# A change to a kernel

A Trainium2 kernel in raw Bass. Each change is traced through the code before it is run; then its result is given, and at the end why.

## The inputs

From the reference program:

~~~python
D_MODEL = 1024
BATCH = 1
SEQ = 256
DEPTH = 2
CONV_CH = 512
CONV_K = 3
GLA_HEADS = 4
GLA_DK = 64
GLA_DV = 128
GLA_KW = GLA_HEADS * GLA_DK
GLA_VW = GLA_HEADS * GLA_DV
GLA_RANK = 16
GLA_TAU = 16.0
GLA_CHUNK = 64
N_BRANCH = 2
IN_SIZES = (CONV_CH, CONV_CH, CONV_CH, GLA_KW, GLA_KW, GLA_VW, GLA_VW, GLA_RANK, D_MODEL, D_MODEL)
IN_COLS = 3 * CONV_CH + 2 * GLA_KW + 2 * GLA_VW + GLA_RANK + 2 * D_MODEL
D_FF = 2816
N_EXPERTS = 8
TOP_K = 2
D_FF_EXPERT = 3584
N_DENSE = (DEPTH + 1) // 2
N_MOE = DEPTH // 2
EPS = 1e-6
kernel_name = "hybrid_conv_gla_moe_block"
_drawn_inputs = setup_inputs
def setup_inputs(seed: int = 0) -> dict:
    key = jax.random.key(seed)
    ks = jax.random.split(key, 24)
    f32 = jnp.float32
    def nrm(k, shape, fan_in):
        return jax.random.normal(k, shape, f32) * (fan_in ** -0.5)
    def gain(k, shape):
        return 1.0 + 0.02 * jax.random.normal(k, shape, f32)
    return {
        "x": jax.random.normal(ks[0], (BATCH, SEQ, D_MODEL), f32),
        "ln1_g": gain(ks[1], (DEPTH, D_MODEL)),
        "w_in": nrm(ks[2], (DEPTH, D_MODEL, IN_COLS), D_MODEL),
        "w_a2": nrm(ks[3], (DEPTH, GLA_RANK, GLA_KW), GLA_RANK),
        "b_a": 0.1 * jax.random.normal(ks[4], (DEPTH, GLA_KW), f32),
        "conv_w": nrm(ks[5], (DEPTH, CONV_K, CONV_CH), CONV_K),
        "gla_norm_g": gain(ks[6], (DEPTH, GLA_DV)),
        "w_branch": nrm(ks[7], (DEPTH, N_BRANCH, CONV_CH, D_MODEL), CONV_CH),
        "w_out": nrm(ks[8], (DEPTH, D_MODEL, D_MODEL), D_MODEL),
        "ln2_g": gain(ks[9], (DEPTH, D_MODEL)),
        "ffn_w_gate": nrm(ks[10], (N_DENSE, D_MODEL, D_FF), D_MODEL),
        "ffn_w_up": nrm(ks[11], (N_DENSE, D_MODEL, D_FF), D_MODEL),
        "ffn_w_down": nrm(ks[12], (N_DENSE, D_FF, D_MODEL), D_FF),
        "w_router": nrm(ks[13], (N_MOE, D_MODEL, N_EXPERTS), D_MODEL),
        "moe_w_gate": nrm(ks[14], (N_MOE, N_EXPERTS, D_MODEL, D_FF_EXPERT), D_MODEL),
        "moe_w_up": nrm(ks[15], (N_MOE, N_EXPERTS, D_MODEL, D_FF_EXPERT), D_MODEL),
        "moe_w_down": nrm(ks[16], (N_MOE, N_EXPERTS, D_FF_EXPERT, D_MODEL), D_FF_EXPERT),
        "final_g": gain(ks[17], (D_MODEL,)),
    }
def setup_inputs(seed=0):
    import zlib
    import numpy as np
    out = dict(_drawn_inputs(seed))
    spreads = {}
    factors = {}
    for name, (base, spread) in spreads.items():
        noise = np.random.default_rng([zlib.crc32(name.encode()), seed]).standard_normal(out[name].shape)
        drawn = base * np.exp(spread * noise) if base else spread * noise
        out[name] = __import__('jax').numpy.asarray(drawn.astype(out[name].dtype))
    for name, factor in factors.items():
        out[name] = (out[name] * factor).astype(out[name].dtype)
    return out
~~~

## The kernel

This version passes the check below. Parts that the changes do not touch are left out, as marked.

~~~python
from contextlib import ExitStack
import numpy as np
import concourse.bass as bass
from concourse import mybir
F32 = mybir.dt.float32
F32R = mybir.dt.float32r
I32 = mybir.dt.int32
F16 = mybir.dt.float16
BF16 = mybir.dt.bfloat16
ALU = mybir.AluOpType
ACT = mybir.ActivationFunctionType
AX = mybir.AxisListType
P = 128
D = 1024
SEQ = 256
TB = SEQ // P
KT = D // P
# ... lines 18 to 23 left out
DV = 128
# ... lines 25 to 29 left out
L = 64
NCH = SEQ // L
FF = 2816
# ... lines 33 to 39 left out
PIECE = CHUNK // 2
R = 6
# ... lines 42 to 64 left out
STEPS = FF // 256
FFN_PIECES = 6 * STEPS
# ... lines 67 to 80 left out
SLOTS = 96
GROUPS = SLOTS // 32
# ... lines 83 to 86 left out
Y_BANK = [6, 7, 0]
SCAT_BANK = [[1, 2, 3, 4], [5, 6, 0, 7]]
QUARTERS = 4
QW = D // QUARTERS
MIX_BASE = [0, MIX_PIECES + FFN_PIECES]
FFN_BASE = MIX_PIECES
# ... lines 93 to 134 left out
def trunk(nc, x_d, ln1_d, w_in_d, w_al_d, w_a2_d, small_d, gla_g_d, w_br_d, w_out_d, ln2_d, fg_d, fu_d, fd_d,
          w_r_d, eg_d, eu_d, ed_d, fin_d, const_d, out_d):
    with ExitStack() as ctx:
        def sb(name, shape, dt=F32):
            return ctx.enter_context(nc.sbuf_tensor(name, shape, dt))
        def sem(name):
            return ctx.enter_context(nc.semaphore(name))
        banks = ctx.enter_context(nc.psum_tensor("banks", [P, 8, 512], F32))
        bank = [banks[:, n, :] for n in range(8)]
        WORK = 16904
        mem = sb("mem", [P, R * CHUNK + WORK])
        def raw(slot, first=0, size=CHUNK):
            if isinstance(slot, int):
                return mem[:, slot * CHUNK + first:slot * CHUNK + first + size]
            return mem[:, bass.ds(slot * CHUNK + first, size)]
        w_hi = sb("w_hi", [P, H, PIECE], F32R)
        w_lo = sb("w_lo", [P, H, PIECE], F32R)
# ... lines 152 to 159 stand in the diff
        fh_hi, fh_lo = (area[:, n * 1024:(n + 1) * 1024].rearrange("p (s k t) -> p s k t", s=2, k=2) for n in (0, 1))
        perm_t = area[:, 1536:2304]
        KEYS = MAX_ITEMS + 1
        LATE = WORK_SLOTS * CHUNK + 768 + ESTEPS * GROUPS * BLOCKS * 32
        KEY_AT = LATE + SEQ // 2
        FETCH_AT = KEY_AT + KEYS * SEQ // 2
        hn_rows = nc.dram_tensor("hn_rows", (SEQ * QUARTERS, QW), F32, kind="Internal").ap()
        y_rows = nc.dram_tensor("y_rows", (LAST * SLOTS, D), F32, kind="Internal").ap()
        key_cols = nc.dram_tensor("key_cols", (KEYS, SEQ), F16, kind="Internal").ap()
        y_out, y_back = gain[:, 0:GROUPS * QW], area[:, 4608:4608 + D].bitcast(F32)
        al_both = area[:, 4096:4096 + DEPTH * KT * 2 * RANK].rearrange("p (l k r) -> p l k r", l=DEPTH, k=KT)
        zeros = sb("zeros", [P, P], F32R)
        wr_raw = sb("wr_raw", [P, KT * NE + KT])
        wr_gain = sb("wr_gain", [P, KT, NE])
        tri_b, ones_b, mask_b = sb("tri_b", [P, P], BF16), sb("ones_b", [P, P], BF16), sb("mask_b", [P, TB, NE], BF16)
        own_b, own_beats = sb("own_b", [P, TB], BF16), sb("own_beats", [P, TB, NE + 1])
# ... lines 176 to 197 left out
        al_raw = carve(3072, DEPTH, KT, RANK)
        one_row = carve(3072 + DEPTH * KT * RANK, P)[0:1, :]
        al = carve(10248, SEQ)
        KEPT = WORK - 4096
        assert KEPT >= max(R * CHUNK, 12808)
        hn = carve(KEPT, TB, D)
        gate = carve(KEPT, 2, KT, SEQ)
        sg = carve(KEPT + 2048, 512)
        hf = carve(KEPT + 2560, 2, 512)
# ... lines 207 to 232 left out
        wa2 = sb("wa2", [2 * RANK, DEPTH, KW])
        glag = sb("glag", [P, DEPTH, DV])
        ss = sb("ss", [P, 2 * TB])
        ms = sb("ms", [P, TB])
        rs = sb("rs", [P, TB])
        oss = sb("oss", [P, TB, HEADS])
        ors = sb("ors", [P, TB, HEADS])
        keys = sb("keys", [P, TB, MAX_ITEMS + 1])
        gates = sb("gates", [P, TB, MAX_ITEMS + 1])
        items = sb("items", [P, 1 + MAX_ITEMS], I32)
        pick_row = sb("pick_row", [P, TOPK, TB], I32)
        pick_gate = sb("pick_gate", [P, TOPK, TB])
        ident = const[:, K_ID:K_ID + P]
        minus_half = sb("minus_half", [P, HEADS])
        first_in, half_made = [sem("first_in0"), sem("first_in1")], sem("half_made")
        params_in = sem("params_in")
        ident_cleared, ident_made, mix_in = sem("ident_cleared"), sem("ident_made"), sem("mix_in")
        x_in = [sem("x_in0"), sem("x_in1")]
        gain_in, gain_spread = sem("gain_in"), sem("gain_spread")
        al_in, al_hi, al_lo, al_full = (sem(n) for n in ("al_in", "al_hi", "al_lo", "al_full"))
        raw_in = [sem(f"raw_in{n}") for n in range(R)]
        moe_in = [sem(f"moe_in{n}") for n in range(RING)]
        half_used = sem("half_used")
        hi_done, lo_done, piece_used = sem("hi_done"), sem("lo_done"), sem("piece_used")
        turned = sem("turned")
        y_full = sem("y_full")
        x_new = sem("x_new")
        sq_done, hn_done = sem("sq_done"), sem("hn_done")
        sq_own = sem("sq_own")
        sq_half, ms_done, rs_done, oms_done, ors_done = (
            sem(n) for n in ("sq_half", "ms_done", "rs_done", "oms_done", "ors_done"))
        th_done, tl_done = sem("th_done"), sem("tl_done")
        dve_step, act_step, pool_step = sem("dve_step"), sem("act_step"), sem("pool_step")
        al_done, z_full, z_read, abs_done, log_done, b_done = (sem(n) for n in (
            "al_done", "z_full", "z_read", "abs_done", "log_done", "b_done"))
        q_done, k_done, v_done, xc_done, silu_done, gate_done, gs_done = (sem(n) for n in (
            "q_done", "k_done", "v_done", "xc_done", "silu_done", "gate_done", "gs_done"))
        eb_done, expo_done, exp_done, qk_done, kd_made, qi_done = (sem(n) for n in (
            "eb_done", "expo_done", "exp_done", "qk_done", "kd_made", "qi_done"))
        kdt_full, kdt_done, inc_full, st_done, sc_full, sc_done, o_full, o_sq, yb_done = (sem(n) for n in (
            "kdt_full", "kdt_done", "inc_full", "st_done", "sc_full", "sc_done", "o_full", "o_sq", "yb_done"))
        o_part = sem("o_part")
        gc_done, pa_done, pb_done = sem("gc_done"), sem("pa_done"), sem("pb_done")
        ya_made, ya_h, ya_l, yt_h, yt_l, mg_made, mg_h, mg_l = (sem(n) for n in (
            "ya_made", "ya_h", "ya_l", "yt_h", "yt_l", "mg_made", "mg_h", "mg_l"))
# ... lines 278 to 283 stand in the diff
        rank_read, counts_read = sem("rank_read"), sem("counts_read")
        perm_done, gather_full, ex_part, ex_done, pt_done = (sem(n) for n in (
            "perm_done", "gather_full", "ex_part", "ex_done", "pt_done"))
        keys_turned, keys_copied = sem("keys_turned"), sem("keys_copied")
        first_logits, last_low, own_scaled, logits_kept = (sem(n) for n in (
            "first_logits", "last_low", "own_scaled", "logits_kept"))
        hn_out, keys_out, keys_in, rows_sum, rows_done, fetch_in = (sem(n) for n in (
            "hn_out", "keys_out", "keys_in", "rows_sum", "rows_done", "fetch_in"))
        esg_done, ehf_done, eh_done = (sem(n) for n in ("esg_done", "ehf_done", "eh_done"))
        y_read, y_stored, picks_done, y_fetched, y_added = (sem(n) for n in (
            "y_read", "y_stored", "picks_done", "y_fetched", "y_added"))
        ey_even, ey_odd, scat_full, scat_done = (sem(n) for n in (
            "ey_even", "ey_odd", "scat_full", "scat_done"))
        stored = sem("stored")
        def turns(ap, parts=2):
            return ap.rearrange("p (b a) -> p a b", b=parts)
        def unturned(ap, blocks=1):
            return ap.rearrange("p (m a b) -> p m b a", m=blocks, b=2)
# ... lines 302 to 307 stand in the diff
            return ap.rearrange("p m (b a) -> p m b a", b=2)
        def later(ap, size):
            return ap.rearrange("p (n s m) -> p n s m", s=2, m=size)[:, :, 1, :]
        def unit_read(l, name):
            kind, n = (name, 0) if name in ("alow", "q", "k") else (name[:2], int(name[2:]))
            if name in ("alow", "q", "k"):
# ... lines 314 to 325 left out
        def _(sp):
            def load(c, src, wait=None):
# ... lines 328 to 331 left out
                dst = raw(c % R).rearrange("p (k n) -> p k n", k=src.shape[1])
                sp.dma_start(dst, src).then_inc(raw_in[c % R], 16)
            def rows(w, k0, nk, c0, ncol):
                return w[k0 * P:(k0 + nk) * P, c0:c0 + ncol].rearrange("(k p) n -> p k n", p=P)
            def load_gain(n, src):
                sp.wait_ge(hn_done, 4 * n)
                sp.dma_start(gain[:, :], src.partition_broadcast(P)).then_inc(gain_in, 16)
            sp.dma_start(gain[0:1, :], ln1_d[0:1, :]).then_inc(gain_in, 16)
            sp.dma_start(x[:, 0, :], x_d[0, 0:P, :]).then_inc(x_in[0], 16)
            def unit_rows(l, n):
# ... lines 342 to 344 left out
                return rows(w_in_d[l], 0, KT, col, 256)
            for part, landed in ((0, first_in[0]), (1, raw_in[0]), (2, first_in[1]), (3, raw_in[1])):
                dst = raw(part // 2, part % 2 * PIECE, PIECE).rearrange("p (k n) -> p k n", k=2)
                sp.dma_start(dst, rows(w_in_d[0], 2 * part, 2, C_V, 512)).then_inc(landed, 16)
# ... lines 349 to 382 left out
            def load_item(i, e, free):
                def put(n, size, src):
                    free(n)
                    slot = place(i, n)[0]
                    sp.dma_start(ring_slot(slot, size), src).then_inc(moe_in[slot], 16)
# ... lines 388 to 421 left out
            for n in range(2 * TB):
                t, cols = n // 2, slice(512 * (n % 2), 512 * (n % 2) + 512)
                sp.wait_ge(hn_done, 4 * 4 + n + 1)
                sp.dma_start(out_d[0, t * P:(t + 1) * P, cols], hn[:, t, cols]).then_inc(stored, 16)
            sp.wait_ge(stored, 16 * 2 * TB)
        @block.scalar
        def _(act):
# ... lines 429 to 434 left out
            def split(q, turn=None, used=None):
# ... lines 436 to 440 left out
                if used is not None:
                    act.wait_ge(piece_used, used)
                elif q >= H:
                    act.wait_ge(piece_used, q - H + 1)
                src = raw(c % R, q % 2 * PIECE, PIECE)
                nc.scalar.copy(w_hi[:, q % H, :], src).then_inc(hi_done, 1)
            def until(q):
                while cur[0] < min(q, MOE_BASE):
                    n = cur[0]
                    split(n)
                    cur[0] += 1
# ... lines 452 to 454 left out
            def norm_squares(n, parts, done=0):
                for p in parts:
# ... lines 457 to 462 left out
                    cols = slice(512 * (p % 2), 512 * (p % 2) + 512)
# ... lines 464 to 466 left out
            def norm_transposed(n, parts):
                for m in parts:
                    act.wait_ge(turned, NORM_TURNED[n] + m + 1)
                    kk, t = 4 * (m % 2), m // 2
                    dst = x_t if n == 3 else xt_hi
                    nc.scalar.copy(dst[:, kk:kk + 4, t * P:(t + 1) * P],
                                   bank[4 * (n % 2) + m][:, :].rearrange("p (k t) -> p k t", k=4)).then_inc(th_done, 1)
            for l in range(DEPTH):
# ... lines 475 to 501 left out
                def value(t, l=l):
                    src = full(l, f"v{t}")
                    nc.scalar.copy(halves(v[:, t:t + 1, :]), unturned(src[:, :])).then_inc(v_done, 1)
# ... lines 505 to 514 left out
                src = full(l, "q")
                nc.scalar.mul(halves(qT[:, :, :]), unturned(src[:, :], HP), DK ** -0.5).then_inc(q_done, 1)
                after(3)
                src = full(l, "k")
                nc.scalar.copy(halves(kT[:, :, :]), unturned(src[:, :], HP)).then_inc(k_done, 1)
                for n in range(2):
                    after(4 + n)
                    src = full(l, f"xc{n}")
                    nc.scalar.copy(halves(cv[:, 2 * n:2 * n + 2, :]), unturned(src[:, :], 2)).then_inc(xc_done, 1)
# ... lines 524 to 530 left out
                for n in range(2):
                    after(10 + n)
                    src = full(l, f"go{n}")
                    nc.scalar.activation(halves(gs[:, n:n + 1, :]), unturned(src[:, :]), ACT.Silu).then_inc(silu_done, 1)
                for n in range(8):
# ... lines 536 to 541 left out
                    src = full(l, name)
                    nc.scalar.activation(halves(gate[:, n // 4, 2 * (n % 4):2 * (n % 4) + 2, :]),
                                         unturned(src[:, :], 2), ACT.Sigmoid).then_inc(gate_done, 1)
# ... lines 545 to 555 left out
                for n in range(2):
                    after(22 + n)
                    for m in range(2):
                        act.wait_ge(mg_made, 4 * l + 2 * n + m + 1)
                        kk = 4 * n + 2 * m
                        nc.scalar.copy(xt_hi[:, kk:kk + 2, :], gate[:, 1, kk:kk + 2, :]).then_inc(mg_h, 1)
# ... lines 562 to 583 left out
                if l == 0:
                    q0 = FFN_BASE
                    for t in range(TB):
                        if t == 0:
                            act.wait_ge(first_gate, 1)
                        else:
                            act.wait_ge(piece_used, q0 + 2)
                        nc.scalar.activation(halves(sg[:, 256 * t:256 * t + 256].unsqueeze(1)),
                                             unturned(bank[FIRST_BANK[t][0]][:, 0:256]), ACT.Silu).then_inc(first_sg, 1)
# ... lines 593 to 599 stand in the diff
                            for n in range(lo, hi):
# ... lines 601 to 608 stand in the diff
                                       hf[:, 1 - s, :].rearrange("p (k t) -> p k t", k=2)).then_inc(fh_h, 1)
                        loop_split(4, 6)
                    with act.Fori(0, (STEPS - 1) // 2 - 1) as r:
                        ffn_step(r, 0)
# ... lines 613 to 626 stand in the diff
            act.wait_ge(dif_done, 1)
            nc.scalar.activation(rt[:, 64:66], rt[:, 66:68], ACT.Exp).then_inc(pex_done, 1)
            def gate_silu(i, s):
                act.wait_ge(half_used, ITEM * i + G_AT[s] + KT)
                if s:
                    act.wait_ge(eh_done, ESTEPS * i + s)
                for g in range(GROUPS):
                    nc.scalar.activation(by_row(msg[:, g, :]), by_pair(bank[g]), ACT.Silu).then_inc(esg_done, 1)
            def output_rows(i):
# ... lines 636 to 641 left out
                for q in range(QUARTERS):
                    dst = y_rows[i * SLOTS:(i + 1) * SLOTS, q * QW:(q + 1) * QW].rearrange("(g s) c -> s g c", g=GROUPS)
                    act.dma_start(dst, y_out[32 * q:32 * q + 32, :].rearrange("p (g c) -> p g c", g=GROUPS)
                                  ).then_inc(y_stored, 16)
            def output_split(used):
                act.wait_ge(half_used, used)
# ... lines 648 to 664 left out
        def _(dve):
# ... lines 666 to 671 left out
            def split(q, done=None):
                dve.wait_ge(hi_done, q + 1 if done is None else done)
                src = raw(q // 2 % R, q % 2 * PIECE, PIECE)
                nc.vector.tensor_tensor(w_lo[:, q % H, :], src, w_hi[:, q % H, :].bitcast(F32),
                                        ALU.subtract).then_inc(lo_done, 1)
            def until(q):
                while cur[0] < min(q, MOE_BASE):
                    n = cur[0]
                    split(n)
                    cur[0] += 1
            def full(l, name):
                dve.wait_ge(piece_used, MIX_BASE[l] + UNIT_PIECES[name])
# ... lines 684 to 688 left out
            def mean_square(n, t):
                dve.wait_ge(sq_half, 2 * n + t + 1)
                dve.wait_ge(sq_done, 4 * n + 2 * t + 2)
                nc.vector.scalar_tensor_tensor(out=ms[:, t:t + 1], in0=ss[:, 2 * t + 1:2 * t + 2], scalar=1.0 / D,
                                               in1=ms[:, t:t + 1], op0=ALU.mult, op1=ALU.add).then_inc(ms_done, 1)
            def scaled(n, p):
                t, cols = p // 2, slice(512 * (p % 2), 512 * (p % 2) + 512)
# ... lines 696 to 715 left out
            def residual_add(p, src, n):
                t, cols = p // 2, slice(512 * (p % 2), 512 * (p % 2) + 512)
                own_x = x[:, t, cols].rearrange("p (b a) -> p b a", b=2)
                nc.vector.tensor_tensor(own_x, own_x, unturned(src[:, :])[:, 0, :, :], ALU.add).then_inc(x_new, 1)
# ... lines 720 to 741 left out
            for l in range(DEPTH):
# ... lines 743 to 832 left out
                for n in range(2):
                    after(6 + n)
                    src = full(l, f"gc{n}")
# ... lines 836 to 848 left out
                def scores(batch):
                    h, first = batch // 2, 4 * (batch % 2)
# ... lines 851 to 853 left out
                    for m in range(first, min(first + 4, NL + 1)):
                        mask = const[:, K_LVL + m * L:K_LVL + (m + 1) * L].bitcast(I32)
                        at = (m - first) * TB * L
                        for a in range(2):
# ... lines 858 to 863 left out
                            for t in range(TB):
                                src = bank[4 + a][:, at + t * L // 2:at + (t + 1) * L // 2]
# ... lines 866 to 869 left out
                for n in range(2):
                    after(8 + n)
                    src = full(l, f"gb{n}")
# ... lines 873 to 898 left out
                for t in range(TB):
# ... lines 900 to 905 left out
                    for h in range(HEADS):
                        cols = slice(h * DV, (h + 1) * DV)
# ... lines 908 to 911 left out
                def branch_a(n):
                    for m in range(2):
                        name = f"ya{2 * n + m}"
                        src = full(l, name)
# ... lines 916 to 918 left out
                        nc.vector.tensor_tensor(half_gate, half_gate, unturned(src[:, :], 2), ALU.mult).then_inc(pa_done, 1)
# ... lines 920 to 928 left out
                for n in range(2):
                    for m in range(2):
                        src = full(l, f"yb{2 * n + m}")
# ... lines 932 to 934 left out
                        nc.vector.tensor_tensor(half_gate, half_gate, unturned(src[:, :], 2), ALU.mult).then_inc(pb_done, 1)
                    until(base + 2 * (22 + n) + 1 + H)
                    for m in range(2):
# ... lines 938 to 941 left out
                        nc.vector.tensor_tensor(gate[:, 1, kk:kk + 2, :], gate[:, 1, kk:kk + 2, :],
                                                gate[:, 0, kk:kk + 2, :], ALU.add).then_inc(mg_made, 1)
                    until(base + 2 * (22 + n) + 2 + H)
                    for m in range(2):
                        kk = 4 * n + 2 * m
                        dve.wait_ge(mg_h, 4 * l + 2 * n + m + 1)
                        nc.vector.tensor_tensor(xt_lo[:, kk:kk + 2, :], gate[:, 1, kk:kk + 2, :],
                                                xt_hi[:, kk:kk + 2, :].bitcast(F32), ALU.subtract).then_inc(mg_l, 1)
                until(base + MIX_PIECES + H - 4)
                def add_mixer(p, l=l):
# ... lines 952 to 954 left out
                    else:
                        dve.wait_ge(piece_used, MIX_BASE[l] + MIX_PIECES - 2 + 2 * half)
                    residual_add(p, bank[UNIT_BANK[f"wo{2 * half + t}"]], 2 * l + 1)
                if l == DEPTH - 1:
                    def weighed(p):
# ... lines 960 to 965 left out
                        cols = slice(512 * half, 512 * half + 512)
                        dst = hn[:, t, :].rearrange("p (q j r) -> p q j r", q=QUARTERS, r=32)[:, :, 4 * half:4 * half + 4, :]
                        return nc.vector.tensor_tensor(dst, quarters(x[:, t, cols]), quarters(gain[:, cols]), ALU.mult)
# ... lines 969 to 1006 left out
                mean_square(n, 1)
                scaled(n, 2)
                scaled(n, 3)
                until(base + MIX_PIECES + H - 2)
                turned_low(n, 2)
# ... lines 1012 to 1021 stand in the diff
                    q0 = FFN_BASE
                    for t in range(TB):
                        dve.wait_ge(first_sg, t + 1)
                        if t == 0:
                            dve.wait_ge(first_up, 1)
                        else:
                            dve.wait_ge(piece_used, q0 + 4)
                        cols = slice(256 * t, 256 * t + 256)
                        nc.vector.tensor_tensor(halves(hf[:, 0:1, cols]), halves(sg[:, cols].unsqueeze(1)),
                                                unturned(bank[FIRST_BANK[t][1]][:, 0:256]), ALU.mult).then_inc(first_hf, 1)
                        until(q0 + 2 * t + 2 + H)
# ... lines 1033 to 1039 stand in the diff
                    with dve.Fori(0, (STEPS - 1) // 2 - 1) as r:
                        for s in range(2):
# ... lines 1042 to 1054 stand in the diff
                return rt[:, at:at + TB]
            def r8(at):
                return rt[:, at:at + TB * NE].rearrange("p (b e) -> p b e", b=TB)
            lg, one1, one2, tmp = r8(0), r8(16), r8(32), r8(48)
            m1, m2, k1, pex, dif, p1, p2 = r2(68), r2(70), r2(72), r2(64), r2(66), r2(74), r2(76)
            scratch, over, run, cnt = r8(80), rt[:, 96:112], rt[:, 112:128], rt[:, 128:136]
# ... lines 1061 to 1092 left out
            step(nc.vector.tensor_reduce(beats, pairs(above), AX.X, ALU.add))
# ... lines 1094 to 1096 left out
            nc.vector.scalar_tensor_tensor(out=keys[:, :, 0:NE],
                                           in0=bank[7][:, 0:TB * NE].rearrange("p (b e) -> p b e", b=TB),
                                           scalar=1.0, in1=mask_b[:, :, :], op0=ALU.add, op1=ALU.mult).then_inc(rank_read, 1)
# ... lines 1100 to 1149 left out
            def add_stored():
                for n in range(TOPK * TB):
                    k, t = n // TB, n % TB
                    dve.wait_ge(y_fetched, 16 * (n + 1))
                    nc.vector.scalar_tensor_tensor(out=x[:, t, :], in0=y_back, scalar=pick_gate[:, k, t:t + 1],
                                                   in1=x[:, t, :], op0=ALU.mult, op1=ALU.add).then_inc(y_added, 1)
# ... lines 1156 to 1158 left out
            def output_split(used):
                dve.wait_ge(half_used, used)
                nc.vector.tensor_copy(ys[:, QW:2 * QW], bank[Y_BANK[1]][:, 0:QW]).then_inc(ey_odd, 1)
            def residual(n, count, i):
                t, half = n // 2, n % 2
                dve.wait_ge(scat_full, count + t + 1)
                b, other = SCAT_BANK[t][2 * half:2 * half + 2]
                own_x = x[:, t, 512 * half:512 * half + 512].rearrange("p (m c) -> p m c", m=2)
                nc.vector.scalar_tensor_tensor(out=own_x, in0=banks[:, b:other + 1:other - b, 0:QW], scalar=gates[:, t, i],
                                               in1=own_x, op0=ALU.mult, op1=ALU.add).then_inc(scat_done, 1)
# ... lines 1169 to 1255 left out
        def _(pool):
# ... lines 1257 to 1272 left out
            for l in range(DEPTH):
# ... lines 1274 to 1283 left out
                for h in range(HP):
                    pool.wait_ge(b_done, l + 1)
                    b_h = bb[:, h, :]
                    for n, m in enumerate(LEVELS):
                        blk = b_h.rearrange("p (a s m) -> p a s m", s=2, m=m)
                        dst = exd[:, n, :].rearrange("p (a s m) -> p a s m", s=2, m=m)
# ... lines 1290 to 1360 left out
        def _(pe):
            def mm(out, lhs, rhs, first=False, last=False):
                return nc.tensor.matmul(out, lhs, rhs, start=first, stop=last, skip_group_check=True)
# ... lines 1364 to 1367 left out
            def piece(q, done=None):
                pe.wait_ge(lo_done, q + 1 if done is None else done)
                return w_hi[:, q % H, :], w_lo[:, q % H, :]
            def pair(p, f):
                return f(p[0]), f(p[1])
# ... lines 1373 to 1379 left out
            def transposes(n, t, j):
                if n < 3:
                    pe.wait_ge(hn_done, 4 * n + 2 * t + j + 1)
                    src = hn
                else:
                    pe.wait_ge(x_new, 4 * 2 + 2 * t + j + 1)
                    src = x
# ... lines 1387 to 1391 left out
            def channels(out, q0, blocks=2, counts=(None, None), ready=None):
                for half in range(2):
                    w = piece(q0 + half, counts[half])
                    w = pair(w, lambda a: a.rearrange("p (k n) -> p k n", k=4))
                    for k in range(4):
                        kk = 4 * half + k
                        if ready is not None and kk % 4 == 0:
                            pe.wait_ge(tl_done, ready + 3 + kk // 4)
                        for b in range(blocks):
                            ins = mm3(out[:, b * SEQ:(b + 1) * SEQ],
                                      pair(w, lambda a: a[:, k, b * P:(b + 1) * P]),
                                      (turns(xt_hi[:, kk, :]), turns(xt_lo[:, kk, :])),
                                      kk == 0 and b == 0, kk == KT - 1 and b == blocks - 1)
                    ins.then_inc(piece_used, 1)
# ... lines 1406 to 1442 left out
            for l in range(DEPTH):
# ... lines 1444 to 1483 left out
                def scores(batch):
                    h, first = batch // 2, 4 * (batch % 2)
# ... lines 1486 to 1490 left out
                    for m in range(first, min(first + 4, NL + 1)):
                        for c in range(NCH):
                            for a in range(2):
                                rows = slice(a * DK, (a + 1) * DK)
                                cols = slice(c * L, (c + 1) * L)
# ... lines 1496 to 1542 left out
                for t in range(TB):
                    for head in range(HEADS):
                        for c in range(2):
                            rows = slice(c * L, (c + 1) * L)
                            cols = slice(head * DV, (head + 1) * DV)
# ... lines 1548 to 1563 left out
                def branch(q0, y, first, names, l=l):
                    outs = [claim(l, name) for name in names]
                    for half in range(2):
                        w = pair(piece(q0 + half), lambda a: a.rearrange("p (k n) -> p k n", k=2))
                        for k in range(2):
                            kk = 2 * half + k
                            if first is not None and k == 0:
                                pe.wait_ge(yt_l, first + half + 1)
# ... lines 1572 to 1576 left out
                        ins.then_inc(piece_used, 1)
# ... lines 1578 to 1596 left out
                def out_piece(kh, half, s, t, l=l, q=q):
                    w = pair(piece(q + 4 * kh + 2 * half + s), lambda a: a.rearrange("p (k n) -> p k n", k=2))
                    pe.wait_ge(mg_l, 4 * l + 2 * kh + s + 1)
                    for k in range(2):
                        kk = 4 * kh + 2 * s + k
                        ins = mm3(outs[2 * half + t][:, :],
                                  (xt_hi[:, kk, t * P:(t + 1) * P], xt_lo[:, kk, t * P:(t + 1) * P]),
                                  pair(w, lambda a: turns(a[:, k, :])), kk == 0, kk == KT - 1)
                    return ins
                for half in range(2):
                    for t in range(TB):
                        outs[2 * half + t] = claim(l, f"wo{2 * half + t}")
                    for s in range(2):
                        for t in range(TB):
                            ins = out_piece(0, half, s, t)
                        ins.then_inc(piece_used, 1)
                for t in range(TB):
                    for half in range(2):
                        for s in range(2):
# ... lines 1616 to 1623 left out
                            if t == TB - 1:
                                ins.then_inc(piece_used, 1)
# ... lines 1626 to 1630 left out
                if l == 0:
                    q0 = FFN_BASE
                    def first_pass(t, u, between=None):
                        for half in range(2):
# ... lines 1635 to 1637 left out
                            w = pair(piece(q0 + 2 * u + half), lambda a: a.rearrange("p (k n) -> p k n", k=4))
                            for k in range(4):
                                kk = 4 * half + k
                                ins = mm3(bank[FIRST_BANK[t][u]][:, 0:256],
                                          (xt_hi[:, kk, t * P:(t + 1) * P], xt_lo[:, kk, t * P:(t + 1) * P]),
                                          pair(w, lambda a: turns(a[:, k, :])), kk == 0, kk == KT - 1)
                            if t == TB - 1:
                                ins.then_inc(piece_used, 1)
# ... lines 1646 to 1660 stand in the diff
                                   pair(w, lambda a: turns(a[:, 512 * half:512 * half + 512])), first, last)
                    def down(q, s, counts, count, first=False):
                        pe.wait_ge(fh_l, count)
                        for k in range(2):
                            w = piece(q + k, done=counts[k])
                            for t in range(TB):
                                for half in range(2):
                                    ins = down_part(w, s, k, t, half, False, first and k == 0)
                            ins.then_inc(piece_used, 1)
                    def first_hidden_turned():
# ... lines 1671 to 1677 stand in the diff
                        transposes(1, 1, 0)
                        transposes(1, 1, 1)
                    first_pass(0, 0)
                    first_pass(0, 1, second_block)
                    first_pass(1, 0)
# ... lines 1683 to 1685 left out
                    q = q0 + 4
# ... lines 1687 to 1689 left out
                    q = q0 + 10
                    up(q, (None,) * 4, 2)
                    down(q + 4, 1, (None, None), 2)
                    with pe.Fori(1, (STEPS - 1) // 2 - 1) as r:
                        for s in range(2):
                            q = q0 + 4 + 6 * s
                            counts = [12 * r + q + n + 1 for n in range(6)]
                            up(q, counts, 2 * r + s + 1)
                            down(q + 4, s, counts[4:], 2 * r + s + 1)
                    q = q0 + 4 + 6 * (STEPS - 3)
                    up(q, (None,) * 4, STEPS - 2)
                    down(q + 4, 0, (None, None), STEPS - 2)
                    up(q + 6, (None,) * 4, STEPS - 1)
                    for t in range(TB):
                        for step_of, s in ((STEPS - 1, 1), (STEPS, 0)):
                            pe.wait_ge(fh_l, step_of)
                            w = [piece(q0 + FFN_PIECES - 4 + 2 * (1 - s) + k) for k in range(2)]
                            for half in range(2):
                                if (t, s, half) == (1, 0, 1):
                                    transposes(2, 0, 0)
                                for k in range(2):
                                    ins = down_part(w[k], s, k, t, half, s == 0 and k == 1)
                                    if (t, half) == (1, 1):
                                        ins.then_inc(piece_used, 1)
                                if s == 0 and (t, half) != (1, 1):
                                    ins.then_inc(y_full, 1)
            def logits(t, half):
                pe.wait_ge(th_done, 12 + 2 * t + half + 1)
                for q in range(4):
# ... lines 1719 to 1721 left out
                    ins = mm(bank[LOGIT_BANK[t]][32 * q:32 * q + 32, 0:P], wr_wide[:, kk, :], x_t[:, kk, t * P:(t + 1) * P],
# ... lines 1723 to 1746 left out
            mm(bank[RANK_BANK[0]][:, 0:1], tri_b[:, :], own_b[:, 0:1], True, True).then_inc(own_full, 1)
# ... lines 1748 to 1754 left out
            mm(bank[RANK_BANK[1]][:, 0:1], ones_b[:, :], own_b[:, 0:1], False, True).then_inc(own_full, 1)
# ... lines 1756 to 1760 left out
            def scatter(count):
                pe.wait_ge(pt_done, count)
                for t in range(TB):
                    for g in (0, 1, 2):
                        if t == 0 and g == 1:
                            pe.wait_ge(ey_odd, count)
                        elif t == 0:
                            pe.wait_ge(ey_even, 2 * count + (g // 2 - 1))
# ... lines 1769 to 1774 left out
            def full_ranks():
# ... lines 1776 to 1778 left out
                mm(bank[7][:, 2 * NE:3 * NE], ones_b[:, :], mask_b[:, 1, :], False, True).then_inc(rank_full, 1)
            def landed(i, n, size):
                slot, count = place(i, n)
                pe.wait_ge(moe_in[slot], count)
# ... lines 1783 to 1793 left out
            def expert_down(i, s):
                for n in range(DOWN):
                    w = landed(i, D_AT[s] + n, PAIR * D).rearrange("p (c d) -> p c d", c=PAIR)
                    for c in range(PAIR):
                        first = s == 0 and n == 0 and c == 0
                        last = s == ESTEPS - 1 and n == DOWN - 1 and c == PAIR - 1
                        for g in range(GROUPS):
                            if isinstance(i, int) and i < LAST:
                                own_bank, cols, fresh = bank[6 + g // 2], slice(g % 2 * QW, (g % 2 + 1) * QW), g % 2 == 0
                            else:
                                own_bank, cols, fresh = bank[Y_BANK[g]], slice(0, QW), True
# ... lines 1805 to 1872 left out
~~~

## The check

Each version is built for the chip and then run in the instruction-level simulator with its race detector on. The run must end, and the outputs must be finite and agree with the reference within bounds. A version can fail by a data race, a semaphore race, a deadlock, NaN or inf, wrong values, a read of memory that it has not written, or a refusal by the build. The simulator fills memory that was never written with NaN and refuses most reads of bytes that still belong to an earlier tile. The race detector takes semaphore waits and drains, with what follows from them, as order. Queue order serves between TensorE's matmuls and transposes, except in the row-tile case below; on another engine it does not order a compute instruction's write after an earlier compute instruction's read, whatever the distance. It also counts as data races, when nothing orders them, two engines on one PSUM bank and 32-partition quadrant, reads included; two matmuls from different row tiles of one tiling mode into one bank and quadrant; and two Pool instructions in which different Q7 cores both read or both write the same 16 partitions, the cores being counted from each operand's start partition. A wait on an engine's compute instruction covers its earlier compute instructions. Most reads of SBUF or PSUM bytes last written under another tensor's name are refused, padding included.

## Change 1, to the kernel above

~~~diff
--- before.py
+++ after.py
@@ -152,8 +152,8 @@
         const = sb("const", [P, K_END])
         x = sb("x", [P, TB, D])
         gain = sb("gain", [P, D])
-        xt_hi = sb("xt_hi", [P, KT, SEQ], F32R)
-        xt_lo = sb("xt_lo", [P, KT, SEQ], F32R)
+        xt = sb("xt", [P, 2, KT, SEQ], F32R)
+        xt_hi, xt_lo = xt[:, 0, :, :], xt[:, 1, :, :]
         area = sb("area", [P, 5632], F32R)
         ya_hi, ya_lo = (area[:, n * 1024:(n + 1) * 1024].rearrange("p (b t) -> p b t", b=CB) for n in (0, 1))
         yb_hi, yb_lo = (area[:, n * 1024:(n + 1) * 1024].rearrange("p (b t) -> p b t", b=CB) for n in (2, 3))
@@ -278,6 +278,7 @@
         first_gate, first_up, first_sg, first_hf, first_turned = (sem(n) for n in (
             "first_gate", "first_up", "first_sg", "first_hf", "first_turned"))
         sg_done, hf_done, fh_h, fh_l = (sem(n) for n in ("sg_done", "hf_done", "fh_h", "fh_l"))
+        gate_summed, up_summed = sem("gate_summed"), sem("up_summed")
         wr_made, wide_made, lgt_full, lgt_read, lg_full, dif_done, pex_done, own_made, own_full, mask_done, rank_full, routed, init_done = (
             sem(n) for n in ("wr_made", "wide_made", "lgt_full", "lgt_read", "lg_full", "dif_done", "pex_done", "own_made", "own_full", "mask_done",
                              "rank_full", "routed", "init_done"))
@@ -302,6 +303,7 @@
         def by_block(ap):
             return ap.rearrange("p k (a b) -> p k b a", b=TB)
         FIRST_BANK = [(3, 1), (0, 2)]
+        GATE_BANKS, UP_BANKS = (0, 3), (1, 2)
         def own(ap, t):
             return ap.rearrange("p (a b) -> p a b", b=TB)[:, :, t]
         def halves(ap):
@@ -593,7 +595,7 @@
                         until(q0 + 2 * t + 2 + H)
                     act.wait_ge(first_turned, 1)
                     nc.scalar.copy(by_block(fh_hi[:, 0, :, :]),
-                                   bank[3][:, :].rearrange("p (k t a) -> p k t a", k=2, t=TB)).then_inc(fh_h, 1)
+                                   bank[4][:, :].rearrange("p (k t a) -> p k t a", k=2, t=TB)).then_inc(fh_h, 1)
                     def ffn_step(r, s):
                         first = q0 + 4 + 6 * s
                         def loop_split(lo, hi):
@@ -601,8 +603,8 @@
                                 q = first + H + n
                                 split(q, turn=16 * r + 16 * (q // 2 // R + 1), used=12 * r + q - H + 1)
                         loop_split(0, 2)
-                        act.wait_ge(piece_used, 12 * r + first + 2)
-                        nc.scalar.activation(sg[:, :], bank[0][:, :], ACT.Silu).then_inc(sg_done, 1)
+                        act.wait_ge(gate_summed, 2 * r + s + 1)
+                        nc.scalar.activation(sg[:, :], sg[:, :], ACT.Silu).then_inc(sg_done, 1)
                         loop_split(2, 4)
                         act.wait_ge(hf_done, 2 * r + s + 2)
                         nc.scalar.copy(fh_hi[:, 1 - s, :, :],
@@ -613,14 +615,14 @@
                         ffn_step(r, 1)
                     cur[0] = q0 + FFN_PIECES - 8
                     until(q0 + FFN_PIECES - 6)
-                    act.wait_ge(piece_used, q0 + FFN_PIECES - 12)
-                    nc.scalar.activation(sg[:, :], bank[0][:, :], ACT.Silu).then_inc(sg_done, 1)
+                    act.wait_ge(gate_summed, STEPS - 2)
+                    nc.scalar.activation(sg[:, :], sg[:, :], ACT.Silu).then_inc(sg_done, 1)
                     until(q0 + FFN_PIECES - 4)
                     act.wait_ge(hf_done, STEPS - 1)
                     nc.scalar.copy(fh_hi[:, 1, :, :], hf[:, 1, :].rearrange("p (k t) -> p k t", k=2)).then_inc(fh_h, 1)
                     until(q0 + FFN_PIECES)
-                    act.wait_ge(piece_used, q0 + FFN_PIECES - 6)
-                    nc.scalar.activation(sg[:, :], bank[0][:, :], ACT.Silu).then_inc(sg_done, 1)
+                    act.wait_ge(gate_summed, STEPS - 1)
+                    nc.scalar.activation(sg[:, :], sg[:, :], ACT.Silu).then_inc(sg_done, 1)
                     act.wait_ge(hf_done, STEPS)
                     nc.scalar.copy(fh_hi[:, 0, :, :], hf[:, 0, :].rearrange("p (k t) -> p k t", k=2)).then_inc(fh_h, 1)
                     until(q0 + FFN_PIECES + H - 4)
@@ -1012,10 +1014,20 @@
                 turned_low(n, 3)
                 if l == 0:
                     until(base + MIX_PIECES + H)
+                    def both_parts(dst, src):
+                        for b in range(2):
+                            ins = nc.vector.tensor_reduce(dst[:, b * SEQ:(b + 1) * SEQ],
+                                                          bank[src[b]].rearrange("p (s t) -> p t s", s=2), AX.X, ALU.add)
+                        return ins
+                    def gate_sum(used):
+                        dve.wait_ge(piece_used, used)
+                        both_parts(sg[:, :], GATE_BANKS).then_inc(gate_summed, 1)
                     def hidden(count, s, used):
+                        dve.wait_ge(piece_used, used)
+                        both_parts(hf[:, s, :], UP_BANKS).then_inc(up_summed, 1)
                         dve.wait_ge(sg_done, count)
-                        dve.wait_ge(piece_used, used)
-                        nc.vector.tensor_tensor(hf[:, s, :], sg[:, :], bank[1][:, :], ALU.mult).then_inc(hf_done, 1)
+                        dve.wait_ge(up_summed, count - 1)
+                        nc.vector.tensor_tensor(hf[:, s, :], hf[:, s, :], sg[:, :], ALU.mult).then_inc(hf_done, 1)
                         dve.wait_ge(fh_h, count)
                         nc.vector.tensor_tensor(fh_lo[:, s, :, :], hf[:, s, :].rearrange("p (k t) -> p k t", k=2),
                                                 fh_hi[:, s, :, :].bitcast(F32), ALU.subtract).then_inc(fh_l, 1)
@@ -1033,7 +1045,7 @@
                     dve.wait_ge(first_hf, TB)
                     dve.wait_ge(fh_h, 1)
                     nc.vector.tensor_tensor(by_block(fh_lo[:, 0, :, :]),
-                                            bank[3][:, :].rearrange("p (k t a) -> p k t a", k=2, t=TB),
+                                            bank[4][:, :].rearrange("p (k t a) -> p k t a", k=2, t=TB),
                                             by_block(fh_hi[:, 0, :, :].bitcast(F32)), ALU.subtract).then_inc(fh_l, 1)
                     dve.sem_inc(sg_done, 1)
                     dve.sem_inc(hf_done, 1)
@@ -1042,13 +1054,18 @@
                             q = q0 + 4 + 6 * s + H
                             for n in range(4):
                                 split(q + n, done=12 * r + q + n + 1)
+                                if n == 1:
+                                    gate_sum(12 * r + q0 + 6 + 6 * s)
                             hidden(2 * r + s + 2, 1 - s, 12 * r + q0 + 8 + 6 * s)
                             for n in range(4, 6):
                                 split(q + n, done=12 * r + q + n + 1)
                     cur[0] = q0 + FFN_PIECES - 8
+                    until(q0 + FFN_PIECES - 6)
+                    gate_sum(q0 + FFN_PIECES - 12)
                     until(q0 + FFN_PIECES - 4)
                     hidden(STEPS - 1, 1, q0 + FFN_PIECES - 10)
                     until(q0 + FFN_PIECES)
+                    gate_sum(q0 + FFN_PIECES - 6)
                     hidden(STEPS, 0, q0 + FFN_PIECES - 4)
                     until(q0 + FFN_PIECES + H - 4)
             def r2(at):
@@ -1646,15 +1663,27 @@
                         if t == 0:
                             ins.then_inc((first_gate, first_up)[u], 1)
                         pe.wait_ge(lo_done, q0 + 2 * u + 2)
+                    def two_parts(out, q, counts):
+                        for half in range(2):
+                            w = piece(q + half, counts[half])
+                            w = pair(w, lambda a: a.rearrange("p (k n) -> p k n", k=4))
+                            for k in range(4):
+                                kk = 4 * half + k
+                                both = xt[:, :, kk, :].rearrange("p s (b a) -> p s a b", b=2)
+                                for b in range(2):
+                                    cols = slice(b * P, (b + 1) * P)
+                                    mm(bank[out[b]][:, :], w[0][:, k, cols], both, kk == 0)
+                                    ins = mm(bank[out[b]][:, 0:SEQ], w[1][:, k, cols], turns(xt_hi[:, kk, :]), False, kk == KT - 1)
+                            ins.then_inc(piece_used, 1)
                     def up(q, counts, free, between=None):
                         if free is not None:
-                            pe.wait_ge(sg_done, free)
-                        channels(bank[0], q, counts=counts[0:2])
+                            pe.wait_ge(gate_summed, free - 1)
+                        two_parts(GATE_BANKS, q, counts[0:2])
                         if between is not None:
                             between()
                         if free is not None:
-                            pe.wait_ge(hf_done, free)
-                        channels(bank[1], q + 2, counts=counts[2:4])
+                            pe.wait_ge(up_summed, free - 1)
+                        two_parts(UP_BANKS, q + 2, counts[2:4])
                     def down_part(w, s, k, t, half, last=False, first=False):
                         return mm3(bank[4 + 2 * t + half][:, :],
                                    (own(fh_hi[:, s, k, :], t), own(fh_lo[:, s, k, :], t)),
@@ -1671,7 +1700,7 @@
                         pe.wait_ge(first_hf, TB)
                         for k in range(2):
                             for t in range(TB):
-                                ins = nc.tensor.transpose(bank[3][:, (2 * k + t) * P:(2 * k + t + 1) * P],
+                                ins = nc.tensor.transpose(bank[4][:, (2 * k + t) * P:(2 * k + t + 1) * P],
                                                           hf[:, 0, 256 * t + k * P:256 * t + (k + 1) * P], ident)
                         ins.then_inc(first_turned, 1)
                     def second_block():
~~~

### Trace

1. The diff in order.
   - `xt_hi` and `xt_lo` become halves of one tensor `xt` [P, 2, KT, SEQ].
   - New semaphores are `gate_summed` and `up_summed`. New bank names are `GATE_BANKS` (0,3) and `UP_BANKS` (1,2).
   - The first hidden block is turned through bank 4 instead of 3 (ACT copy, DVE subtract, PE transpose).
   - ACT's Silu reads `sg` in place after `gate_summed`, no longer bank 0 after `piece_used`.
   - DVE gains `both_parts` and `gate_sum`. `hidden` sums into `hf`, then multiplies in place.
   - Calls to `gate_sum` are added in the loop and the tail.
   - PE's `up` uses `two_parts` and waits on the new semaphores.

2. `xt`. Size is unchanged: 2·8·256 words against two tensors of 8·256. The old names are slices with the same dtype and index order, so `xt_hi[:, kk, ...]` addresses three dims as before. Every byte is written and read under the name `xt`. The definition of `x_t` is left out.

3. Arithmetic of `two_parts`. `both` is [P, 2, 128, 2] with steps 2048, 1, 128: 512 moving columns, one bank of fp32. Within each half, column 2a+b is token 128b+a, which is what `turns` gives.
   - At kk=0, b=0, the start flag clears bank 0 and writes w_hi·x_hi to columns 0..255 and w_hi·x_lo to 256..511. The next matmul adds w_lo·x_hi on 0..255 with its bits set.
   - b=1 starts in its own bank 3, so neither start clears the other's bits. That matters because the Trainium skill's PSUM page says a start clears the whole bank.
   - At kk=7 the sums hold three products, split in two halves.
   - `"p (s t) -> p t s"` reduced over X adds column t to 256+t. Destination `b*SEQ` matches the layout `channels` gave. Each reduce has one fp32 PSUM input and an fp32 SBUF output, legal on VectorE.
   - `skip_group_check=True` covers the first matmul, which never sets stop.

4. Counts. FFN has STEPS = 2816/256 = 11, FFN_PIECES = 66. The loop runs r = 0..3, since the tail takes counts 10 and 11.
   - Step 1: gate pieces q0+4, q0+5; `gate_sum(q0+6)` makes `gate_summed` 1. ACT waits 2·0+0+1 = 1.
   - Middle, r=2, s=1 (step 6): `gate_sum(24+q0+12)` = q0+36; the step's gate pieces are q0+34, q0+35. ACT waits 6.
   - Tail: step 9 ends its gate at q0+54 = q0+66-12, step 10 at q0+60 = q0+66-6. ACT waits 9 and 10.
   - `hidden(c)` raises `up_summed` to c-1 and waits for c-1: 1 at c=2, 10 at c=11.
   - PE step m has `free` = m and waits for m-1 on both: 1 at step 2, 9 at step 10. All values agree.

5. Can the new waits close a cycle? In the loop ACT splits n=0,1, then waits `gate_summed`. DVE needs only those two splits before `gate_sum`, and splits 2 and 3 after it need ACT past its Silu. PE's gate at step m needs sum m-1, already issued at the earlier step.
   - PE's up pieces need `up_summed` m-1, made in `hidden(m)`, also earlier.
   - The loop's last split, first+H+5 with first=q0+46, precedes `cur` = q0+58, so H=6.
   - Tail: ACT splits 58, 59, then waits sum 9; DVE splits 58, 59, then `gate_sum(q0+54)`. Both go to 62, with `hidden(10)` following.
   - ACT splits 62..65, the last needing `piece_used` q0+60. PE reaches that after sum 9 and `fh_l` 9, both past. DVE then sums step 10.
   - No cycle.

6. Is `sg` rewritten while still read? Its readers are ACT's Silu and DVE's multiply. Queue order on DVE does not serve. `hidden(c)` waits `fh_h` c, and ACT's copy for it waits `hf_done` c, the multiply's own increment. Hence multiply c is complete before the next `gate_sum`. Silu c was waited through `sg_done`. For the first sum, `dve.wait_ge(first_hf, TB)` covers the first multiplies and, behind them, the first Silus.

7. `hf[:, s]` is now written before the `sg_done` wait, so the previous readers at c-2 matter. ACT's copy was waited by `fh_h`. The DVE subtract reading the same half raises `fh_l` to c-2; does DVE ever see it finished? `hidden(c)` first waits `piece_used` through up step c-1, and PE had already run `down(c-2)`, which waits `fh_l` c-2. That closes it.
   - At c=2, `hf[:, 1]` overlays the tail of `gate`. Its readers fed `mg_l`, which PE waited before `wo`, far before these pieces.
   - At c=3, `hf[:, 0]` was read by PE transposes, earlier in PE order than the awaited piece.
   - The in-place multiply waits `up_summed` c-1, so the same-engine read after write is ordered. The subtract follows `fh_h` c.

8. `sg_done` has two incrementers: DVE's `sem_inc` and ACT. The wait for 2 needs both, and ACT's first now depends on `gate_summed`, signalled by DVE after its `sem_inc`. Ordering became tighter.

9. Bank 4. Norm 1's first transpose uses bank 4+0, read by ACT and DVE's `turned_low`. `first_hidden_turned` waits `first_hf` 2, a DVE instruction later than `turned_low(n, 3)`; those low parts follow ACT's copies. The second block uses banks 6 and 7. DVE reads bank 4 after `fh_h` 1, so the two readers never meet. The first `down` writes bank 4 after `fh_l` 1 with start set, so both readings are past.

10. Banks 0..3 at the first `up`. Banks 0 and 3 were read by the two first Silus, banks 2 and 1 by the two first multiplies. The call is in left-out lines. The old code also overwrote bank 0, read by the second Silu; bank 3's reader is the earlier ACT instruction, covered by any wait on the second. Bank 2 needs `first_hf` 2, which `first_hidden_turned` waits; its printed role as `between` puts it before the up half. The exact call stays unseen.

11. Steady state: DVE sums 0 and 3 while PE writes 1 and 2, then 1 and 2 while PE works in 4..7; reuse waits for the sums. At the end `transposes(2, 0, 0)` goes to bank 0 after `fh_l` 11, behind both last sums.

12. No fault is found. The riskiest new access is the early sum into `hf[:, s]` over the DVE subtract's read, closed by `dve.wait_ge(piece_used, used)` through PE's `pe.wait_ge(fh_l, count)`. What remains is the unseen first call of `up` and acceptance of the three-free-dim moving operand, for which the Trainium skill's SBUF page gives a 4-D layout. The forecast is a pass.

Verdict before the run: it passes the check (chance of passing: 85 in 100).

### Result

The version passed the check. It also gave the right result on a Trainium2 chip.

## Why change 1 passed

A near version was refused by the build:

~~~text
AssertionError: tensor_tensor: in0 and in1 cannot both be in PSUM; an instruction reads at most one non-scalar input from PSUM (copy one to SBUF first)
  line 666, in trunk: @block.vector
  line 1056, in _: gate_sum(12 * r + q0 + 6 + 6 * s)
  line 1022, in gate_sum: both_parts(sg[:, :], GATE_BANKS).then_inc(gate_summed, 1)
  line 1018, in both_parts: return nc.vector.tensor_tensor(dst.rearrange("p (b t) -> p b t", b=2), src[:, :, 0:SEQ],
~~~

From that version to this one:

~~~diff
--- before.py
+++ after.py
@@ -304,5 +304,5 @@
             return ap.rearrange("p k (a b) -> p k b a", b=TB)
         FIRST_BANK = [(3, 1), (0, 2)]
-        GATE_BANKS, UP_BANKS = banks[:, 0:4:3, :], banks[:, 1:3, :]
+        GATE_BANKS, UP_BANKS = (0, 3), (1, 2)
         def own(ap, t):
             return ap.rearrange("p (a b) -> p a b", b=TB)[:, :, t]
@@ -1016,6 +1016,8 @@
                     until(base + MIX_PIECES + H)
                     def both_parts(dst, src):
-                        return nc.vector.tensor_tensor(dst.rearrange("p (b t) -> p b t", b=2), src[:, :, 0:SEQ],
-                                                       src[:, :, SEQ:2 * SEQ], ALU.add)
+                        for b in range(2):
+                            ins = nc.vector.tensor_reduce(dst[:, b * SEQ:(b + 1) * SEQ],
+                                                          bank[src[b]].rearrange("p (s t) -> p t s", s=2), AX.X, ALU.add)
+                        return ins
                     def gate_sum(used):
                         dve.wait_ge(piece_used, used)
@@ -1671,6 +1673,6 @@
                                 for b in range(2):
                                     cols = slice(b * P, (b + 1) * P)
-                                    mm(out[:, b, :], w[0][:, k, cols], both, kk == 0)
-                                    ins = mm(out[:, b, 0:SEQ], w[1][:, k, cols], turns(xt_hi[:, kk, :]), False, kk == KT - 1)
+                                    mm(bank[out[b]][:, :], w[0][:, k, cols], both, kk == 0)
+                                    ins = mm(bank[out[b]][:, 0:SEQ], w[1][:, k, cols], turns(xt_hi[:, kk, :]), False, kk == KT - 1)
                             ins.then_inc(piece_used, 1)
                     def up(q, counts, free, between=None):
~~~

The easiest place to break is adding the two halves of a product, which now lie side by side in one PSUM bank: columns 0 to 255 and 256 to 511.

The near version added them with one `tensor_tensor`, giving `src[:, :, 0:SEQ]` as one input and `src[:, :, SEQ:2 * SEQ]` as the other. Both are PSUM reads, and the build stopped with "in0 and in1 cannot both be in PSUM". The rule is in the message, and the Trainium skill's PSUM page agrees: a VectorE instruction takes at most one tensor input from PSUM, and on trn2 the second would read as zeros with no error.

The passing version reads `bank[src[b]].rearrange("p (s t) -> p t s", s=2)` as the single input of `tensor_reduce`, and folds the innermost pair with `AX.X, ALU.add`. Two such reduces, one per bank, fill `dst[:, b * SEQ:(b + 1) * SEQ]`. Later products read SBUF only: `hf[:, s, :]` times `sg[:, :]`.

The counts hold too. `gate_summed` and `up_summed` each reach 10, and PE waits for `free - 1`, from 1 to 9. From `hidden(3)` on, the early write into `hf[:, s, :]` sits behind `dve.wait_ge(piece_used, used)`, which PE reaches only after the previous block's `pe.wait_ge(fh_l, count)`; the first `down` call is in left-out lines.

The trace in hindsight. The forecast was right. Step 3 decided it: it checked that each reduce has one fp32 PSUM input, exactly what the near version lacked, and that each start flag clears only its own bank. Steps 4 to 7 recount correctly, save one phrase. Step 7 says `hf[:, 1]` "overlays the tail of `gate`"; from KEPT it covers words 3072 to 3583, while `gate` runs to 4095, so the overlap is `gate[:, 1, 4:6, :]`. The readers named and the ordering still hold. Step 10 rested on the left-out first call of `up`, and step 9 partly on the first `down`. Step 10 also speaks of the "printed role as `between`" of `first_hidden_turned`, but no printed line passes it to `up`; the only function the printed lines pass as `between` is `second_block`, so that role was an inference. The passing run settles both, and the build's acceptance of the moving operand with three free dims; the correct chip run agrees.

To carry over. When a change makes VectorE add two partial sums that both lie in PSUM, check how many tensor inputs of each instruction come from PSUM; a `tensor_reduce` over one rearranged bank has one, a `tensor_tensor` over two slices has two.
